# S5 output stage: per-group PSUM layout for the y accumulation, row-tiled state matmuls, and the GELU readers that follow

A Trainium2 kernel in raw Bass, reviewed for correctness before it was run.

## The reference

~~~python
import math
import jax, jax.numpy as jnp
from jax import lax
import numpy as np
D_MODEL = 1024
BATCH = 1
SEQ = 256
DEPTH = 2
CONV_WIDTH = D_MODEL // 2
CONV_HEAD_DIM = 64
N_CONV_HEADS = CONV_WIDTH // CONV_HEAD_DIM
CONV_K = 3
SSM_WIDTH = D_MODEL - CONV_WIDTH
SSM_GROUP = 16
SSM_GROUPS = SSM_WIDTH // SSM_GROUP
SSM_STATE = 64
MIX_WIDTH = CONV_WIDTH + SSM_WIDTH
IN_COLS = 3 * CONV_WIDTH + SSM_WIDTH
D_FF = ((8 * D_MODEL // 3 + 127) // 128) * 128
PLE_DIM = 256
EPS = 1e-6
DT_MIN = 1e-3
DT_MAX = 1e-1
kernel_name = "hymba_style_conv_s5_macaron_trunk"
def rmsnorm(x, g):
    xf = x.astype(jnp.float32)
    xf = xf * lax.rsqrt(jnp.mean(xf * xf, axis=-1, keepdims=True) + EPS)
    return (xf * g.astype(jnp.float32)).astype(x.dtype)
def swiglu(u, w_gate, w_up, w_down):
    return (jax.nn.silu(u @ w_gate) * (u @ w_up)) @ w_down
def short_conv_group(z_b, z_c, z_v, conv_w, conv_b):
    v = z_c * z_v
    rhs = conv_w.astype(v.dtype)[:, None, :]
    y = lax.conv_general_dilated(
        v, rhs, window_strides=(1,), padding=[(CONV_K - 1, 0)],
        dimension_numbers=("NWC", "WIO", "NWC"), feature_group_count=CONV_WIDTH)
    return z_b * (y + conv_b.astype(v.dtype))
def s5_group(u_s, A_re, A_im, B_re, B_im, C_re, C_im, D, log_dt, glu_w, glu_b):
    f32 = jnp.float32
    bsz, L, _ = u_s.shape
    u = u_s.astype(f32).reshape(bsz, L, SSM_GROUPS, SSM_GROUP)
    ar, ai = A_re.astype(f32), A_im.astype(f32)
    dt = jnp.exp(log_dt.astype(f32))[:, None]
    mag = jnp.exp(ar * dt)
    ph = ai * dt
    lb_re, lb_im = mag * jnp.cos(ph), mag * jnp.sin(ph)
    nr, ni = lb_re - 1.0, lb_im
    den = ar * ar + ai * ai
    f_re = (nr * ar + ni * ai) / den
    f_im = (ni * ar - nr * ai) / den
    br, bi = B_re.astype(f32), B_im.astype(f32)
    bb_re = f_re[..., None] * br - f_im[..., None] * bi
    bb_im = f_re[..., None] * bi + f_im[..., None] * br
    bu_re = jnp.einsum("blgh,gph->blgp", u, bb_re)
    bu_im = jnp.einsum("blgh,gph->blgp", u, bb_im)
    a_re = jnp.broadcast_to(lb_re[None, None], (1, L, SSM_GROUPS, SSM_STATE))
    a_im = jnp.broadcast_to(lb_im[None, None], (1, L, SSM_GROUPS, SSM_STATE))
    def combine(e1, e2):
        a1r, a1i, b1r, b1i = e1
        a2r, a2i, b2r, b2i = e2
        return (a1r * a2r - a1i * a2i,
                a1r * a2i + a1i * a2r,
                a2r * b1r - a2i * b1i + b2r,
                a2r * b1i + a2i * b1r + b2i)
    _, _, h_re, h_im = lax.associative_scan(combine, (a_re, a_im, bu_re, bu_im), axis=1)
    y = (jnp.einsum("blgp,ghp->blgh", h_re, C_re.astype(f32))
         - jnp.einsum("blgp,ghp->blgh", h_im, C_im.astype(f32))
         + D.astype(f32) * u)
    y = y.reshape(bsz, L, SSM_WIDTH)
    zg = jax.nn.gelu(y)
    out = zg * jax.nn.sigmoid(zg @ glu_w.astype(f32) + glu_b.astype(f32))
    return out.astype(u_s.dtype)
def setup_inputs(seed: int = 0) -> dict:
    key = jax.random.key(seed)
    ks = iter(jax.random.split(key, 40))
    nrm = lambda shape, s: jax.random.normal(next(ks), shape, jnp.float32) * s
    gain = lambda shape: 1.0 + nrm(shape, 0.02)
    n = jnp.arange(SSM_STATE, dtype=jnp.float32)
    log_dt = jax.random.uniform(next(ks), (DEPTH, SSM_GROUPS), jnp.float32,
                                math.log(DT_MIN), math.log(DT_MAX))
    return {
        "x": nrm((BATCH, SEQ, D_MODEL), 1.0),
        "p": nrm((DEPTH, BATCH, SEQ, PLE_DIM), 1.0),
        "ffn1_norm": gain((DEPTH, D_MODEL)),
        "ffn1_w_gate": nrm((DEPTH, D_MODEL, D_FF), D_MODEL ** -0.5),
        "ffn1_w_up": nrm((DEPTH, D_MODEL, D_FF), D_MODEL ** -0.5),
        "ffn1_w_down": nrm((DEPTH, D_FF, D_MODEL), D_FF ** -0.5),
        "mix_norm": gain((DEPTH, D_MODEL)),
        "w_in": nrm((DEPTH, D_MODEL, IN_COLS), D_MODEL ** -0.5),
        "conv_w": nrm((DEPTH, CONV_K, CONV_WIDTH), CONV_K ** -0.5),
        "conv_b": nrm((DEPTH, CONV_WIDTH), 0.02),
        "ssm_A_re": -0.5 + nrm((DEPTH, SSM_GROUPS, SSM_STATE), 0.01),
        "ssm_A_im": math.pi * n + nrm((DEPTH, SSM_GROUPS, SSM_STATE), 0.01),
        "ssm_B_re": nrm((DEPTH, SSM_GROUPS, SSM_STATE, SSM_GROUP), (2 * SSM_GROUP) ** -0.5),
        "ssm_B_im": nrm((DEPTH, SSM_GROUPS, SSM_STATE, SSM_GROUP), (2 * SSM_GROUP) ** -0.5),
        "ssm_C_re": nrm((DEPTH, SSM_GROUPS, SSM_GROUP, SSM_STATE), (2 * SSM_STATE) ** -0.5),
        "ssm_C_im": nrm((DEPTH, SSM_GROUPS, SSM_GROUP, SSM_STATE), (2 * SSM_STATE) ** -0.5),
        "ssm_D": nrm((DEPTH, SSM_GROUPS, SSM_GROUP), 1.0),
        "ssm_log_dt": log_dt,
        "glu_w": nrm((DEPTH, SSM_WIDTH, SSM_WIDTH), SSM_WIDTH ** -0.5),
        "glu_b": nrm((DEPTH, SSM_WIDTH), 0.02),
        "conv_out_norm": gain((DEPTH, CONV_WIDTH)),
        "ssm_out_norm": gain((DEPTH, SSM_WIDTH)),
        "w_out": nrm((DEPTH, MIX_WIDTH, D_MODEL), MIX_WIDTH ** -0.5),
        "ffn2_norm": gain((DEPTH, D_MODEL)),
        "ffn2_w_gate": nrm((DEPTH, D_MODEL, D_FF), D_MODEL ** -0.5),
        "ffn2_w_up": nrm((DEPTH, D_MODEL, D_FF), D_MODEL ** -0.5),
        "ffn2_w_down": nrm((DEPTH, D_FF, D_MODEL), D_FF ** -0.5),
        "ple_norm": gain((DEPTH, D_MODEL)),
        "ple_w_gate": nrm((DEPTH, D_MODEL, D_MODEL), D_MODEL ** -0.5),
        "ple_w_proj": nrm((DEPTH, PLE_DIM, D_MODEL), PLE_DIM ** -0.5),
        "final_norm": gain((D_MODEL,)),
    }
def reference(x, p, ffn1_norm, ffn1_w_gate, ffn1_w_up, ffn1_w_down, mix_norm, w_in,
              conv_w, conv_b, ssm_A_re, ssm_A_im, ssm_B_re, ssm_B_im, ssm_C_re, ssm_C_im,
              ssm_D, ssm_log_dt, glu_w, glu_b, conv_out_norm, ssm_out_norm, w_out,
              ffn2_norm, ffn2_w_gate, ffn2_w_up, ffn2_w_down, ple_norm, ple_w_gate,
              ple_w_proj, final_norm):
    h = x
    for i in range(DEPTH):
        h = h + 0.5 * swiglu(rmsnorm(h, ffn1_norm[i]), ffn1_w_gate[i], ffn1_w_up[i], ffn1_w_down[i])
        z = rmsnorm(h, mix_norm[i]) @ w_in[i]
        z_b = z[..., :CONV_WIDTH]
        z_c = z[..., CONV_WIDTH:2 * CONV_WIDTH]
        z_v = z[..., 2 * CONV_WIDTH:3 * CONV_WIDTH]
        z_s = z[..., 3 * CONV_WIDTH:]
        y_a = short_conv_group(z_b, z_c, z_v, conv_w[i], conv_b[i])
        y_s = s5_group(z_s, ssm_A_re[i], ssm_A_im[i], ssm_B_re[i], ssm_B_im[i],
                       ssm_C_re[i], ssm_C_im[i], ssm_D[i], ssm_log_dt[i], glu_w[i], glu_b[i])
        y = jnp.concatenate([rmsnorm(y_a, conv_out_norm[i]), rmsnorm(y_s, ssm_out_norm[i])], axis=-1)
        h = h + y @ w_out[i]
        h = h + 0.5 * swiglu(rmsnorm(h, ffn2_norm[i]), ffn2_w_gate[i], ffn2_w_up[i], ffn2_w_down[i])
        gate = jax.nn.sigmoid(rmsnorm(h, ple_norm[i]) @ ple_w_gate[i])
        h = h + (p[i] @ ple_w_proj[i]) * gate
    return rmsnorm(h, final_norm)
_drawn_inputs = setup_inputs
def setup_inputs(seed=0):
    import zlib
    import numpy as np
    out = dict(_drawn_inputs(seed))
    spreads = {}
    factors = {'ffn1_norm': 4.585,
     'conv_b': 4.423,
     'ssm_A_re': 200.0,
     'glu_b': 8.0,
     'conv_out_norm': 19.386,
     'ssm_out_norm': 18.548,
     'ffn2_norm': 7.444,
     'ple_norm': 200.0,
     'final_norm': 21.328,
     'ssm_A_im': 29.952,
     'ssm_B_re': 40.648,
     'ssm_B_im': 41.416,
     'ssm_C_re': 40.936,
     'ssm_C_im': 41.152,
     'ssm_log_dt': 33.232}
    for name, (base, spread) in spreads.items():
        noise = np.random.default_rng([zlib.crc32(name.encode()), seed]).standard_normal(out[name].shape)
        drawn = base * np.exp(spread * noise) if base else spread * noise
        out[name] = __import__('jax').numpy.asarray(drawn.astype(out[name].dtype))
    for name, factor in factors.items():
        out[name] = (out[name] * factor).astype(out[name].dtype)
    return out
~~~

## The kernel before

This version passed the check below.

Parts that the change does not touch are left out, as marked.

~~~python
import math
from contextlib import ExitStack
import concourse.bass as bass
from concourse import mybir
F32 = mybir.dt.float32
F32R = mybir.dt.float32r
I32 = mybir.dt.int32
ALU = mybir.AluOpType
ACT = mybir.ActivationFunctionType
P = 128
D = 1024
SEQ = 256
DEPTH = 2
NT = SEQ // P
KD = D // P
CW = D // 2
NCH = CW // P
FF = 2816
FC = 256
NFC = FF // FC
PLE = 256
EPS = 1e-6
UNIT = 2048
SLOTS = 3
T = 4
NCK = SEQ // T
NB = 16
GRP = 16
ST = 64
U_FFN1 = 0
U_IN = U_FFN1 + 3 * NFC
U_GLU = U_IN + 8
U_WOUT_A0 = U_GLU + 1
U_WOUT_A1 = U_WOUT_A0 + 1
U_WOUT_S = U_WOUT_A1 + 1
U_FFN2 = U_WOUT_S + 2
U_PROJ = U_FFN2 + 3 * NFC
U_GATE = U_PROJ + 1
UNITS = U_GATE + 4
assert UNITS % SLOTS == 0 and UNITS == 84
IN_COLS = [1536, 1792, 512, 1024, 768, 1280, 0, 256]
V_NORM = [0, 8, 16, 24]
V_CW, V_CB, V_GB, V_GA, V_GS = 32, 44, 48, 52, 56
V_AR, V_AI, V_LDT, V_D = 60, 76, 96, 112
LOG2E = 1.4426950408889634
LN2_HI, LN2_LO = 0.693359375, -2.12194440e-4
ROUND = 12582912.0
# ... lines 48 to 50 left out
GELU_C = math.sqrt(2 / math.pi)
UA = 8
DVE_LINKS = 6
NPV = 13
NBC = 5
NB_B = 2
ACC = (2, 3, 4, 5)
SIDE_BANKS = (0, 1, 6, 7)
GLU_BANKS = (6, 7, 0, 1)
E_BANKS = ((6, 7, 2, 3), (6, 7, 3, 5))
EA = (0, 2)
STAT = (256, 0)
TURNED = (2, 3, 7)
def trunk(nc, x, p, ffn1_norm, ffn1_w_gate, ffn1_w_up, ffn1_w_down, mix_norm, w_in, conv_w, conv_b,
# ... lines 65 to 67 left out
    with ExitStack() as ctx:
        def sb(name, shape, dt=F32):
            return ctx.enter_context(nc.sbuf_tensor(name, shape, dt))
        def sem(name):
            return ctx.enter_context(nc.semaphore(name))
        ps = ctx.enter_context(nc.psum_tensor("ps", [P, 8, 512], F32))
# ... lines 74 to 106 left out
        hTb = hTf[:].rearrange("p k (t n) -> p t k n", t=NT)
        hidden_ps = lambda: ps[:, 6, :].rearrange("p (k n) -> p k n", k=2)
        u4 = bufB[:, :].rearrange("p (b c) -> p b c", b=NB)
        bufA = sb("bufA", [P, 2048])
        pp = bufA[:, :].rearrange("p (t n) -> p t n", t=NT)
# ... lines 112 to 114 left out
        sqy = bufA[:, 0:1024].rearrange("p (i n) -> p i n", i=NCH)
        t1 = bufA[:, 0:1024]
        cy = bufA[:, 1024:2048].rearrange("p (i n) -> p i n", i=NCH)
        vv = sb("vv", [P, NCH, SEQ + 2])
        ctmp = sb("ctmp", [P, SEQ])
        pvec0 = ctmp[:, 0:P]
        rsb = ctmp
        Gr = sb("Gr", [P, NB, T + 1, 32])
        Gi = sb("Gi", [P, NB, T + 1, 32])
        taps = sb("taps", [P, NB, P])
        kc = sb("kc", [P, NB, 32])
        dtmp = pnat[:].rearrange("p t d -> p (t d)").rearrange("p (b c) -> p b c", b=NB)
        cosT = sb("cosT", [P, NB, NCK])
        sinT = sb("sinT", [P, NB, NCK])
        decay = sb("decay", [P, NB, NCK])
        regE = sb("regE", [P, 4096])
        Er = regE[:, 0:2048].rearrange("p (b s c) -> p b s c", b=NB, s=T)
        Ei = regE[:, 2048:4096].rearrange("p (b s c) -> p b s c", b=NB, s=T)
        Sr = regE[:, 0:1024].rearrange("p (b c) -> p b c", b=NB)
        Si = regE[:, 1024:2048].rearrange("p (b c) -> p b c", b=NB)
        zr, zi = regE[:, 2048:2560], regE[:, 2560:3072]
        za, zb = regE[:, 3072:3584], regE[:, 3584:4096]
        regT = sb("regT", [P, 4096])
        ETr = regT[:, 0:2048].rearrange("p (b c) -> p b c", b=NB)
        ETi = regT[:, 2048:4096].rearrange("p (b c) -> p b c", b=NB)
        th = regT[:, 2048:3072]
        zgT = regT[:, 3072:4096].rearrange("p (i n) -> p i n", i=NCH)
        cnat = regT[:, 0:1024].rearrange("p (r q d c) -> p r q d c", r=2, q=4, d=2)
        br = regT[:, 1024:1280].rearrange("p (b h) -> p b h", b=NB)
        bi = regT[:, 1280:1536].rearrange("p (b h) -> p b h", b=NB)
        cr = regT[:, 1536:1792].rearrange("p (b h) -> p b h", b=NB)
        nci = regT[:, 1792:2048].rearrange("p (b h) -> p b h", b=NB)
        bbr = regT[:, 2048:2304].rearrange("p (b h) -> p b h", b=NB)
        bbi = regT[:, 2304:2560].rearrange("p (b h) -> p b h", b=NB)
        pa = regT[:, 2560:3072].rearrange("p (b h) -> p b h", b=NB)
        pb = regT[:, 3072:3584].rearrange("p (b h) -> p b h", b=NB)
        kcf = kc[:].rearrange("p b c -> p (b c)")
        u4q = bufB[:, :].rearrange("p (i q c) -> p i q c", i=NCH, q=4)
        yq = ps[:, 6:8, :].rearrange("p h (k q c) -> p h q k c", k=T, q=4)
        zgq = zgT.rearrange("p (h e) (c k) -> p h k e c", h=2, k=T)
        thv = th.rearrange("p (i n) -> p i n", i=NCH)
        ld = [sem(f"ld{s}") for s in range(SLOTS)]
        first_ld, second_ld, b_ld = sem("first_ld"), sem("second_ld"), sem("b_ld")
        wh_done, wl_half, wl_done, wt_used = sem("wh_done"), sem("wl_half"), sem("wl_done"), sem("wt_used")
        x_ld = [sem(f"x_ld{t}") for t in range(NT)]
        vec0_ld, vec_ld, bc_ld, fin_ld, stored = (sem(n) for n in ("vec0_ld", "vec_ld", "bc_ld", "fin_ld", "stored"))
        consts = sem("consts")
        pv_full, pvt_ps, pvt_done = sem("pv_full"), sem("pvt_ps"), sem("pvt_done")
        pvt0_ps, pvt0_done = sem("pvt0_ps"), sem("pvt0_done")
        x_ready = sem("x_ready")
        xt_ps, tg_done, uh_done, ul_done = sem("xt_ps"), sem("tg_done"), sem("uh_done"), sem("ul_done")
        ssq_done, rs_done = sem("ssq_done"), sem("rs_done")
        gu_t0, sil_done, hid_done, down_t0 = sem("gu_t0"), sem("sil_done"), sem("hid_done"), sem("down_t0")
        ht_turned, hh_done, hl_done, acc_t0 = sem("ht_turned"), sem("hh_done"), sem("hl_done"), sem("acc_t0")
        ct_ps, ct_done, pt_ps, pth_done = sem("ct_ps"), sem("ct_done"), sem("pt_ps"), sem("pth_done")
        ptl_done, hgb_done = sem("ptl_done"), sem("hgb_done")
        ssm_ready, et_ps, et_done = sem("ssm_ready"), sem("et_ps"), sem("et_done")
        etd_done = sem("etd_done")
        kt_ps, kt_done = sem("kt_ps"), sem("kt_done")
        kc_ps, kc_done, kc_full, taps_done = sem("kc_ps"), sem("kc_done"), sem("kc_full"), sem("taps_done")
        rsx_done, ems_done, z_out, u4a_done, u4d_done = (
            sem("rsx_done"), sem("ems_done"), sem("z_out"), sem("u4a_done"), sem("u4d_done"))
        diag_done, rsb_ps, rsb_done, us_done = sem("diag_done"), sem("rsb_ps"), sem("rsb_done"), sem("us_done")
        c_out, cv_done = sem("c_out"), sem("cv_done")
        dl_ps, rot_in, scan_done, rot_out, s_done, y_ps = (
            sem("dl_ps"), sem("rot_in"), sem("scan_done"), sem("rot_out"), sem("s_done"), sem("y_ps"))
        convd_done, sq_done, sqs_done, st_ps, msy_done, rsy_done = (
            sem("convd_done"), sem("sq_done"), sem("sqs_done"), sem("st_ps"), sem("msy_done"),
            sem("rsy_done"))
        yh_done, yl_done, xa_done = sem("yh_done"), sem("yl_done"), sem("xa_done")
        ysq_done, cub_done, tanh_done, zg_done = sem("ysq_done"), sem("cub_done"), sem("tanh_done"), sem("zg_done")
        zt_ps, ze_done, zgh_done, zgl_done, s0_done = (
            sem("zt_ps"), sem("ze_done"), sem("zgh_done"), sem("zgl_done"), sem("s0_done"))
# ... lines 188 to 191 left out
        PER_SLOT = UNITS // SLOTS
        FFN_BASE = (U_FFN1, U_FFN2)
# ... lines 194 to 205 left out
        def _(sp):
# ... lines 207 to 209 left out
            first = raw[:, 0, :].rearrange("p (k g c) -> p k g c", k=4, g=2)
            for g, w in enumerate((ffn1_w_gate, ffn1_w_up)):
                sp.dma_start(first[:, 0:2, g, :],
                             w[0, 0:2 * P, 0:FC].rearrange("(k p) c -> p k c", p=P)).then_inc(first_ld, 16)
            def unit(l, n, slot, halves):
                sp.wait_ge(wl_done, l * UNITS + n + 1)
                sp.sem_inc(passed, 1)
                for dst, src in halves:
                    sp.dma_start(dst, src).then_inc(ld[slot], 16)
            def rows(slot, w2d, row):
                v = w2d[bass.ds(row, 2 * P), :].rearrange("(k p) n -> p k n", p=P)
                return [(raw[:, slot, k * D:(k + 1) * D], v[:, k, :]) for k in range(2)]
            def gate_up(slot, wg, wu, col, part):
                dst = raw[:, slot, :].rearrange("p (k g c) -> p k g c", k=4, g=2)
                return [(dst[:, :, g, :], w[part * 512:(part + 1) * 512, bass.ds(col, FC)].rearrange("(k p) c -> p k c", p=P))
                        for g, w in enumerate((wg, wu))]
            def ffn(l, base, wg, wu, wd, then=None, later=None, middle=None, after=None):
                def chunk(i, parts):
# ... lines 228 to 230 left out
                def back(i):
                    slot = (base + 1) % SLOTS
                    unit(l, i * 3 + (base + 1), slot, rows(slot, wd, (i - 1) * FC))
                for part in range(2):
                    slot = (base + part) % SLOTS
                    halves = gate_up(slot, wg, wu, 0, part)
                    if l == 0 and base + part < 2:
                        if part == 1:
                            sp.dma_start(xres[:, 1, :], x[0, P:2 * P, :]).then_inc(x_ld[1], 16)
# ... lines 240 to 242 left out
                    unit(l, base + part, slot, halves)
                if l == 0 and base == U_FFN1:
                    vectors(0)
                    sp.wait_ge(ld[0], 32)
# ... lines 247 to 322 left out
        def _(act):
# ... lines 324 to 350 left out
            def last_squares(q):
                act.wait_ge(x_ready, DEPTH * 16 + 16 + q + 1)
                nc.scalar.activation(vv[:, 2 * (q % 2):2 * (q % 2) + 2, 2:SEQ + 2],
                                     xres[:, q // 2, (q % 2) * 512:(q % 2) * 512 + 512].rearrange("p (i n) -> p i n", i=2),
                                     ACT.Square, scale=1.0 / 32, accum_out=ssqf[:, q:q + 1]).then_inc(ssq_done, 1)
            def norm_H(l, m, q):
                t, h, turn = q // 2, q % 2, norm_turn(l, m, q)
# ... lines 358 to 398 left out
            def silus(l, f, i, unit_b, between=None):
                for t in range(NT):
                    if t == 1 and between:
                        between()
                    if t == 0:
# ... lines 404 to 408 left out
            def hidden_H(l, f, i):
                act.wait_ge(ht_turned, l * (2 * NFC) + i + (f * NFC + 1))
                src = hidden_ps()
                if not (isinstance(i, int) and i == 0):
                    act.wait_ge(wt_used, used(l, i * 3 + (FFN_BASE[f] + 1)))
                    src = hTf[:]
# ... lines 415 to 439 left out
            def ffn(l, f):
# ... lines 441 to 446 left out
                if l + f == 0:
                    silus(0, 0, 0, 1, lambda: split_at(0, 2))
                    split_at(0, 3)
                else:
                    silus(l, f, 0, base + 1, between)
                if f == 1 and l + 1 < DEPTH:
                    vectors_turned(l + 1, 0)
                def step(i):
                    hidden_H(l, f, i - 1)
                    for part in range(3):
# ... lines 457 to 459 left out
                        split(l, i * 3 + u, u % SLOTS, i + (u // SLOTS + 1))
                        if part == 0 and f == 0 and isinstance(i, int):
                            c_turned(l, 0)
                            c_turned(l, 1)
# ... lines 464 to 468 left out
            def split_y(l, k, gain):
                src = (cy, zgT)[k]
                if k == 0:
                    act.wait_ge(wt_used, used(l, U_IN + 7))
                for i in range(NCH):
                    if k == 0 and i % 2 == 0:
                        act.wait_ge(z_out, l * 4 + (3 + i // 2))
                    elif i % 2 == 0:
                        act.wait_ge(yy_done, l * 2 + (i // 2 + 1))
                    nc.scalar.activation(uH[:, y_at(k, i), :], src[:, i, :], ACT.Copy,
                                         scale=pvT[:, l, gain + i:gain + i + 1]).then_inc(yh_done, 1)
                if k == 1:
                    act.wait_ge(msy_done, l * 2 + 1)
                nc.scalar.activation(sqy, src, ACT.Square).then_inc(sq_done, 1)
            def mixer(l):
                def drive_in(h):
                    act.wait_ge(us_done, l * 2 + (h + 1))
                    for n in range(UA):
                        s, q = n % 4, n // 4
                        nc.scalar.activation(u4q[32 * s:32 * s + 32, 2 * h:2 * h + 2, q, :], zq[32 * q:32 * q + 32, h, :, :, s],
                                             ACT.Copy).then_inc(u4a_done, 1)
                def place_taps(k):
                    for s in range(T - k):
                        nc.scalar.activation(taps[32 * s:32 * s + 32, :, 32 * (s + k):32 * (s + k) + 32],
                                             kc[32 * (3 - k):32 * (3 - k) + 32], ACT.Copy).then_inc(taps_done, 1)
                def conv_first(i):
                    act.wait_ge(z_out, l * 4 + (i // 2 + 1))
                    nc.scalar.activation(cy[:, i, :], vv[:, i, 2:SEQ + 2], ACT.Identity,
                                         scale=pvT[:, l, V_CW + NCH * 2 + i:V_CW + NCH * 2 + i + 1],
                                         bias=pvT[:, l, V_CB + i:V_CB + i + 1]).then_inc(cv_done, 1)
                def y_squares(h):
                    act.wait_ge(y_ps, l * 2 + (h + 1))
                    nc.scalar.activation(t1[:, 512 * h:512 * h + 512], ps[:, 6 + h, :], ACT.Square).then_inc(ysq_done, 1)
                def gelu_tanh(h):
                    at = slice(512 * h, 512 * h + 512)
                    act.wait_ge(cub_done, l * 2 + (h + 1))
                    nc.scalar.activation(th[:, at], t1[:, at], ACT.Tanh, scale=GELU_C).then_inc(tanh_done, 1)
                def gelu_evac(h):
                    act.wait_ge(zt_ps, l * 2 + (h + 1))
                    nc.scalar.activation(zgq[:, h], ps[:, 2 + h, :].rearrange("p (k e c) -> p k e c", k=T, e=2),
                                         ACT.Copy, scale=0.5).then_inc(ze_done, 1)
                def gelu_H(h):
                    act.wait_ge(ze_done, l * 2 + (h + 1))
                    if h == 1:
                        act.wait_ge(wt_used, used(l, U_IN + 7))
                    dst = hTH[:] if h == 0 else uH[:, NCH + 2:NCH + 4, :]
                    nc.scalar.activation(dst, zgT[:, 2 * h:2 * h + 2, :], ACT.Copy).then_inc(zgh_done, 1)
                drive_in(0)
                E_turned(l, 1, 2)
                act.wait_ge(ul_done, l * 16 + 8)
                act.wait_ge(rsb_done, l * 2 + 1)
                nc.scalar.activation(rsb2, rsb[:], ACT.Square).then_inc(rsb_done, 1)
                split_at(l, U_IN + 3)
                act.wait_ge(kc_full, l + 1)
                place_taps(0)
                drive_in(1)
                split_at(l, U_IN + 4)
                place_taps(1)
                place_taps(2)
                place_taps(3)
                act.wait_ge(pvt_done, l + 1)
                nc.scalar.activation(hgb[:], pvT[:, l, V_GB:V_GB + NCH], ACT.Copy, scale=0.5).then_inc(hgb_done, 1)
                split_at(l, U_IN + 5)
# ... lines 532 to 561 left out
            def embedding(l):
# ... lines 563 to 569 left out
                def gate(q):
                    if q == 0:
                        act.wait_ge(acc_t0, l * 5 + 5)
                    if q == 2 and l + 1 == DEPTH:
                        act.wait_ge(last_half, 1)
                    elif q >= 2:
# ... lines 576 to 630 left out
        def _(dve):
# ... lines 632 to 714 left out
            def ffn(l, f):
# ... lines 716 to 725 left out
                def params_L():
                    dve.wait_ge(pth_done, l + 1)
                    nc.vector.tensor_tensor(pTL[:], ps[:, TURNED[2], :].rearrange("p (k n) -> p k n", k=2),
                                            pTH[:].bitcast(F32), ALU.subtract).then_inc(ptl_done, 1)
                def step(i, turned=True, params=False):
                    hidden_L(l, f, i - 1)
                    for part in range(3):
# ... lines 733 to 737 left out
                        split(l, i * 3 + u, u % SLOTS)
                        if part == 0 and params:
                            params_L()
                step(1, params=f == 0)
                with dve.Fori(2, NFC - 1) as i:
                    step(i)
                step(NFC - 1, turned=False)
                for t in range(NT):
                    dve.wait_ge(hh_done, l * (2 * NFC + 2) + (f * (NFC + 1) + NFC + t))
# ... lines 747 to 767 left out
            def v_evac(l, h):
                dve.wait_ge(wt_used, used(l, U_IN + 3 + 2 * h))
                dve.wait_ge(c_out, l * 2 + (h + 1))
                i = slice(2 * h, 2 * h + 2)
                nc.vector.tensor_tensor(vv[:, i, 2:SEQ + 2], ps[:, 1, :].rearrange("p (i n) -> p i n", i=2), cy[:, i, :],
                                        ALU.mult).then_inc(z_out, 1)
            def b_evac(l, h):
                dve.wait_ge(wt_used, used(l, U_IN + 6 + h))
                dve.wait_ge(convd_done, l * 4 + 2 * (h + 1))
                i = slice(2 * h, 2 * h + 2)
                nc.vector.tensor_tensor(cy[:, i, :], ps[:, h, :].rearrange("p (i n) -> p i n", i=2), cy[:, i, :],
                                        ALU.mult).then_inc(z_out, 1)
            def tables(h):
                cs = slice(8 * h, 8 * h + 8)
                return [a[:, cs, :].rearrange("p b c -> p (b c)") for a in (cosT, sinT, decay)]
            def rotate_in(l, h):
# ... lines 784 to 800 left out
            def rotate_out(l, h):
                cs = slice(8 * h, 8 * h + 8)
                co, si = cosT[:, cs, 0:NCK - 1], sinT[:, cs, 0:NCK - 1]
                sr, si_ = Sr[:, cs, 1:NCK], Si[:, cs, 1:NCK]
                vr, vi, va, vb = (a.rearrange("p (b c) -> p b c", b=8)[:, :, 0:NCK - 1] for a in (zr, zi, za, zb))
                dve.wait_ge(scan_done, l * 4 + (2 * h + 2))
                for o, a, b in ((sr, vr, co), (va, vi, si), (si_, vi, co), (vb, vr, si)):
                    nc.vector.tensor_tensor(o, a, b, ALU.mult).then_inc(rot_out, 1)
                dve.wait_ge(rot_out, l * 8 + (4 * h + 2))
                nc.vector.tensor_tensor(sr, sr, va, ALU.subtract).then_inc(s_done, 1)
                dve.wait_ge(rot_out, l * 8 + (4 * h + 4))
                nc.vector.tensor_tensor(si_, si_, vb, ALU.add).then_inc(s_done, 1)
            def rest_y(l, k, gain):
                src = (cy, zgT)[k]
                for i in range(NCH):
                    dve.wait_ge(yh_done, l * 8 + (4 * k + i + 1))
                    nc.vector.scalar_tensor_tensor(uL[:, y_at(k, i), :], src[:, i, :], pvT[:, l, gain + i:gain + i + 1],
                                                   uH[:, y_at(k, i), :].bitcast(F32), ALU.mult, ALU.subtract).then_inc(yl_done, 1)
            def mean_y(l, k):
                dve.wait_ge(st_ps, l * 2 + (k + 1))
                mean = ps[:, 2 * k, STAT[k]:STAT[k] + NT]
                if k == 0:
                    dve.wait_ge(ems_done, l + 1)
                    nc.vector.scalar_tensor_tensor(ms_y[:, 0, :], mean, 1.0 / CW, ms[:], ALU.mult, ALU.add).then_inc(msy_done, 1)
                else:
                    nc.vector.tensor_scalar(ms_y[:, 1, :], mean, 1.0 / CW, 4 * EPS, ALU.mult, ALU.add).then_inc(msy_done, 1)
            def conv(l, i):
                cw = lambda j: pvT[:, l, V_CW + NCH * j + i:V_CW + NCH * j + i + 1]
                o = cy[:, i, :]
                dve.wait_ge(cv_done, l * 4 + (i + 1))
                link(l, nc.vector.scalar_tensor_tensor(o, vv[:, i, 1:SEQ + 1], cw(1), o, ALU.mult, ALU.add))
                nc.vector.scalar_tensor_tensor(o, vv[:, i, 0:SEQ], cw(0), o, ALU.mult, ALU.add).then_inc(convd_done, 1)
            def mixer(l):
                def cubic(h):
                    at = t1[:, 512 * h:512 * h + 512]
                    dve.wait_ge(ysq_done, l * 2 + (h + 1))
                    link(l, nc.vector.tensor_scalar(at, at, 0.044715, 1.0, ALU.mult, ALU.add))
                    nc.vector.tensor_tensor(at, ps[:, 6 + h, :], at, ALU.mult).then_inc(cub_done, 1)
                def gelu(h):
                    at = t1[:, 512 * h:512 * h + 512]
                    dve.wait_ge(tanh_done, l * 2 + (h + 1))
                    nc.vector.scalar_tensor_tensor(at, th[:, 512 * h:512 * h + 512], 1.0,
                                                   ps[:, 6 + h, :], ALU.add, ALU.mult).then_inc(zg_done, 1)
                def gelu_L(h):
                    dve.wait_ge(zgh_done, l * 2 + (h + 1))
                    at = (slice(None), slice(NCH + 2, NCH + 4))
                    high, low = (hTH[:], hTL[:]) if h == 0 else (uH[at], uL[at])
                    nc.vector.tensor_tensor(low, zgT[:, 2 * h:2 * h + 2, :], high.bitcast(F32),
                                            ALU.subtract).then_inc(zgl_done, 1)
                scaled_u(l, 0)
                E_turned(l, 1, 1)
                drive_in(l, 0)
                E_turned(l, 1, 3)
                split_at(l, U_IN + 3)
                rotate_in(l, 0)
                scaled_u(l, 1)
                drive_in(l, 1)
                scan(l, 0)
                split_at(l, U_IN + 4)
                rotate_out(l, 0)
                rotate_in(l, 1)
                c_evac(l, 0)
                v_evac(l, 0)
                split_at(l, U_IN + 5)
                scan(l, 1)
                rotate_out(l, 1)
                c_evac(l, 1)
                cubic(0)
                split_at(l, U_IN + 6)
                gelu(0)
                conv(l, 0)
                conv(l, 1)
                split_at(l, U_IN + 7)
# ... lines 874 to 946 left out
            def weighted(q):
                if q == 0:
                    dve.wait_ge(fin_ld, 16)
                t, at = q // 2, slice(512 * (q % 2), 512 * (q % 2) + 512)
                dve.wait_ge(x_ready, DEPTH * 16 + 16 + q + 1)
                nc.vector.tensor_tensor(pp[:, t, at], xres[:, t, at], regT[:, at], ALU.mult).then_inc(fin_x, 1)
# ... lines 953 to 982 left out
        def _(pool):
# ... lines 984 to 1035 left out
            def spread_steps(l):
                pool.wait_ge(pool_link, links[0])
                pool.wait_ge(vec_ld, (l + 1) * (16 * NPV))
                g.tensor_copy(pvec[V_LDT:V_LDT + NB, :].rearrange("b (g p) -> b g p", g=2),
                              ldt[V_LDT:V_LDT + NB, :].unsqueeze(2).to_broadcast([NB, 2, ST])).then_inc(pv_full, 1)
            def setup_E(l):
                pool.wait_ge(pvt_done, l + 1)
# ... lines 1043 to 1199 left out
        def _(pe):
# ... lines 1201 to 1286 left out
            def turn_tile0(l, m):
                q0 = 4 if m in (1, 2) else 5
                return {q0: lambda: turn_x(l, m, 0), q0 + 1: lambda: turn_x(l, m, 1)}
            def down(l, f, i, n, slot, first=False, **more):
                pe.wait_ge(hl_done, l * (2 * NFC + 2) + i + (f * (NFC + 1) + 1))
                rows2(l, n, hTH, hTL, 0, ACC, first, False, slot=slot, **more)
            def last_down(l, f):
                done = l * (2 * NFC + 2) + (f + 1) * (NFC + 1)
                pe.wait_ge(hl_done, done - 1)
                rows2(l, FFN_BASE[f] + 3 * NFC - 1, hTH, hTL, 0, ACC, False, True, say_t0=acc_t0,
                      beside=[turn_tile0(l, (1, 3)[f])], between=lambda: pe.wait_ge(hl_done, done))
            def turn_hidden(l, f, i):
                pe.wait_ge(hid_done, l * (4 * NFC) + i * 2 + (f * 2 * NFC + 2))
# ... lines 1300 to 1341 left out
            def ffn(l, f):
# ... lines 1343 to 1348 left out
                for t in range(NT):
                    pe.wait_ge(hid_done, l * (4 * NFC) + (f * 2 * NFC + t + 1))
                    gate_up_tile((base + 2) % SLOTS, 0, t)
                    if f == 1 and t == 1 and l + 1 < DEPTH:
                        turn_vectors(l + 1)
                turn_hidden(l, f, 0)
# ... lines 1355 to 1370 left out
                n = base + 3 * i + 1
                down(l, f, i - 1, n, n % SLOTS, say_t0=down_t0, between=lambda: turn_hidden(l, f, i))
                last_down(l, f)
            def w_in_unit(l, j, between=None):
# ... lines 1375 to 1389 left out
                for i in range(2):
                    if i == 1 and between:
                        between()
                    for k in range(KD):
                        c = slice(i * P, (i + 1) * P)
                        last = mm3(ps[:, j % 2, i * SEQ:(i + 1) * SEQ], w[:, k, c], r[:, k, c], uH[:, k, :], uL[:, k, :],
                                   k == 0, k == KD - 1)
                last.then_inc(wt_used, 1)
            def turn_E(l, r, b):
                if r == 1 and b == 0:
                    pe.wait_ge(et_done, l * 4 + 1)
                elif r == 1 and b < 3:
                    pe.wait_ge(etd_done, l * 4 + b)
                elif r == 1:
# ... lines 1404 to 1409 left out
                last.then_inc(et_ps, 1)
            def spread_scale(l):
                pe.wait_ge(tg_done, l * 16 + 8)
                pe.wait_ge(diag_done, l * 2 + 2)
                for t in range(NT):
                    last = mul(ps[:, 4, t * P:(t + 1) * P], ones[:], diag[:, t, :], start=True, stop=True)
                last.then_inc(rsb_ps, 1)
            def stats(l, k):
                pe.wait_ge(sqs_done, l * 2 + (k + 1))
                for t in range(NT):
                    last = mul(ps[:, 2 * k, STAT[k] + t:STAT[k] + t + 1], sqy[:, 0, t * P:(t + 1) * P], ones[:, 0:1], start=True, stop=True)
                last.then_inc(st_ps, 1)
            def mixer(l):
                def drive(h):
                    pe.wait_ge(u4a_done, l * (2 * UA) + UA * (h + 1))
                    pe.wait_ge(u4d_done, l * (2 * (16 - UA)) + (16 - UA) * (h + 1))
                    pe.wait_ge(rsb_done, l * 2 + 1)
                    pe.wait_ge(et_done, l * 4 + (3 + h))
                    pe.wait_ge(etd_done, l * 4 + (3 + h))
                    for b in range(8 * h, 8 * h + 8):
                        c = slice(NCK * (b % 8), NCK * (b % 8) + NCK)
                        mul(ps[:, 2 + h, c], ETr[:, b, :], u4[:, b, :], start=True, stop=True)
                        last = mul(ps[:, 4 + h, c], ETi[:, b, :], u4[:, b, :], start=True, stop=True)
                    last.then_inc(dl_ps, 1)
                def outputs(h):
                    if h == 0:
                        pe.wait_ge(taps_done, l * 10 + 10)
                    pe.wait_ge(s0_done, l * 2 + 2)
                    pe.wait_ge(s_done, l * 4 + 2 * (h + 1))
                    for q in range(4):
                        for n in range(3):
                            for e in range(2):
                                b = 4 * (2 * h + e) + q
                                states, table = ((u4[:, b, :], taps[:, b, :].rearrange("p (k c) -> p k c", k=T)),
                                                 (Sr[:, b, :], Gr[:, b, 1:T + 1, :]),
                                                 (Si[:, b, :], Gi[:, b, 1:T + 1, :]))[n]
                                last = mul(yq[64 * e:64 * e + 64, h, q], states, table,
                                           start=n == 0, stop=n == 2)
                    last.then_inc(y_ps, 1)
                def turn_y(h):
                    pe.wait_ge(zg_done, l * 2 + (h + 1))
                    for k in range(T):
                        last = nc.tensor.transpose(ps[:, 2 + h, P * k:P * k + P], t1[:, 512 * h + P * k:512 * h + P * k + P], ident[:])
                    last.then_inc(zt_ps, 1)
                pe.wait_ge(ssm_ready, l * 2 + 1)
                pe.wait_ge(ptl_done, l + 2)
                for r in range(4):
                    tap_round(l, r)
                turn_x(l, 1, 2)
                turn_x(l, 1, 3)
                for b in range(4):
                    turn_E(l, 0, b)
                turn_taps(l)
                w_in_unit(l, 0)
                spread_scale(l)
                for b in range(4):
                    turn_E(l, 1, b)
                w_in_unit(l, 1, lambda: drive(0))
                w_in_unit(l, 2)
                drive(1)
                w_in_unit(l, 3)
                outputs(0)
                w_in_unit(l, 4)
                w_in_unit(l, 5)
                outputs(1)
                w_in_unit(l, 6)
                turn_y(0)
                turn_y(1)
                w_in_unit(l, 7)
                take(l, U_GLU)
                pe.wait_ge(zg_done, l * 2 + 2)
                w = wH[:, U_GLU % SLOTS, :].rearrange("p (k c) -> p k c", k=NCH)
                r = wL[:, U_GLU % SLOTS, :].rearrange("p (k c) -> p k c", k=NCH)
                for h in range(2):
                    pe.wait_ge(zgl_done, l * 2 + (h + 1))
                    for i in range(NCH):
                        if h == 0 and i >= 2:
                            pe.wait_ge(z_out, l * 4 + (i + 1))
                        for k in range(2 * h, 2 * h + 2):
                            c = slice(i * P, (i + 1) * P)
                            high, low = (hTH[:, k, :], hTL[:, k, :]) if h == 0 else (uH[:, NCH + k, :], uL[:, NCH + k, :])
                            last = mm3(ps[:, GLU_BANKS[i], 0:SEQ], w[:, k, c], r[:, k, c], high, low, k == 0, k == NCH - 1)
                        if h == 1 and i == 1:
                            last.then_inc(glu_h0, 1)
                last.then_inc(wt_used, 1)
                pe.wait_ge(yl_done, l * 8 + 2)
                rows2(l, U_WOUT_A0, uH, uL, 0, ACC, True, False)
                pe.wait_ge(th2_done, l * 4 + 4)
                stats(l, 0)
                pe.wait_ge(yl_done, l * 8 + 4)
                rows2(l, U_WOUT_A1, uH, uL, 2, ACC, False, True, say_t0=acc_t0)
                pe.wait_ge(msy_done, l * 2 + 1)
                pe.wait_ge(yl_done, l * 8 + 6)
                rows2(l, U_WOUT_S, uH, uL, y_at(1, 0), SIDE_BANKS, True, False)
                pe.wait_ge(xa_done, l * 4 + 4)
                stats(l, 1)
                pe.wait_ge(yl_done, l * 8 + 8)
                rows2(l, U_WOUT_S + 1, uH, uL, y_at(1, 2), SIDE_BANKS, False, True, say_t0=acc_t0,
                      beside=[turn_tile0(l, 2)])
            def embedding(l):
                if l + 1 < DEPTH:
                    pe.wait_ge(pvt_done, l + 2)
                rows2(l, U_PROJ, pTH, pTL, 0, SIDE_BANKS, True, True,
                      between=lambda: (turn_x(l, 3, 2), turn_x(l, 3, 3)))
                pe.wait_ge(ul_done, l * 16 + 14)
                rows2(l, U_GATE, uH, uL, 0, ACC, True, False, between=lambda: pe.wait_ge(ul_done, l * 16 + 16))
                rows2(l, U_GATE + 1, uH, uL, 2, ACC, False, False)
                pe.wait_ge(pp_done, l * 4 + 4)
                turned = {5: lambda: (turn_x(l + 1, 0, 0), turn_x(l + 1, 0, 1))} if l + 1 < DEPTH else {}
                if l + 1 == DEPTH:
                    for j in (2, 3):
                        take(l, U_GATE + j)
                        last = rows_tile((U_GATE + j) % SLOTS, uH, uL, 2 * j, ACC, 0, False, j == 3)
                    last.then_inc(acc_t0, 1)
                    for h in range(2):
                        for j in (2, 3):
                            for k in range(2):
                                at = (slice(None), 2 * j + k, slice(P, 2 * P))
                                slot, w = (U_GATE + j) % SLOTS, slice(D * k + 512 * h, D * k + 512 * h + 512)
                                last = mm3(ps[:, ACC[2 + h], :], uH[at], uL[at], wH[:, slot, w], wL[:, slot, w],
                                           False, j == 3 and k == 1)
                        if h == 0:
                            last.then_inc(last_half, 1)
                    last.then_inc(wt_used, 2)
                    return
                for t in range(NT):
                    for j in (2, 3):
                        n = U_GATE + j
                        if t == 0:
                            take(l, n)
                        last = rows_tile(n % SLOTS, uH, uL, 2 * j, ACC, t, False, j == 3, [turned] if j == 3 else ())
                        if t == 1:
                            last.then_inc(wt_used, 1)
                        elif j == 3:
                            last.then_inc(acc_t0, 1)
            def warm(count):
                for _ in range(count):
                    mul(ps[:, 6, 0:P], ident[:], ident[:], start=True, stop=True)
            warm(5)
            pe.wait_ge(vec0_ld, 16)
# ... lines 1550 to 1558 left out
_INS = ["x", "p", "ffn1_norm", "ffn1_w_gate", "ffn1_w_up", "ffn1_w_down", "mix_norm", "w_in", "conv_w", "conv_b",
# ... lines 1560 to 1562 left out
def kernel(**inputs):
# ... lines 1564 to 1569 left out
    for name in _INS:
        a = _np.ascontiguousarray(inputs[name])
        arrays[f"in_{name}_dram"] = a
        args.append(nc.dram_tensor(f"in_{name}_dram", a.shape, _mybir.dt.from_np(a.dtype), kind="ExternalInput").ap())
    args.append(nc.dram_tensor("out_0_dram", (1, SEQ, D), F32, kind="ExternalOutput").ap())
# ... lines 1575 to 1578 left out
~~~

## The change

Each state block holds two groups of 64 states, and the gain tables are block-diagonal, so a full 128-row contraction spends half its work on zeros. The change splits the state products into 64-row matmuls, one per group, so that four tiles of the PE array (row group g, column half e) can work side by side. To keep the two row tiles out of one PSUM bank, group g goes to bank 6+g and the halves h share each bank as columns 0:256 and 256:512. The square, cubic and GELU steps read the new layout, and the GELU step writes `t1` back in the old order so the transposes are untouched.

~~~diff
--- before.py
+++ after.py
@@ -149,9 +149,11 @@
         pa = regT[:, 2560:3072].rearrange("p (b h) -> p b h", b=NB)
         pb = regT[:, 3072:3584].rearrange("p (b h) -> p b h", b=NB)
         kcf = kc[:].rearrange("p b c -> p (b c)")
         u4q = bufB[:, :].rearrange("p (i q c) -> p i q c", i=NCH, q=4)
-        yq = ps[:, 6:8, :].rearrange("p h (k q c) -> p h q k c", k=T, q=4)
+        yq = ps[:, 6:8, :].rearrange("p g (h k q c) -> p g h q k c", h=2, k=T, q=4)
+        yg = lambda h: ps[:, 6:8, 256 * h:256 * h + 256]
+        by_group = lambda a: a.rearrange("p (g x) -> p g x", g=2)
         zgq = zgT.rearrange("p (h e) (c k) -> p h k e c", h=2, k=T)
         thv = th.rearrange("p (i n) -> p i n", i=NCH)
         ld = [sem(f"ld{s}") for s in range(SLOTS)]
         first_ld, second_ld, b_ld = sem("first_ld"), sem("second_ld"), sem("b_ld")
@@ -497,9 +499,9 @@
                                          scale=pvT[:, l, V_CW + NCH * 2 + i:V_CW + NCH * 2 + i + 1],
                                          bias=pvT[:, l, V_CB + i:V_CB + i + 1]).then_inc(cv_done, 1)
                 def y_squares(h):
                     act.wait_ge(y_ps, l * 2 + (h + 1))
-                    nc.scalar.activation(t1[:, 512 * h:512 * h + 512], ps[:, 6 + h, :], ACT.Square).then_inc(ysq_done, 1)
+                    nc.scalar.activation(by_group(t1[:, 512 * h:512 * h + 512]), yg(h), ACT.Square).then_inc(ysq_done, 1)
                 def gelu_tanh(h):
                     at = slice(512 * h, 512 * h + 512)
                     act.wait_ge(cub_done, l * 2 + (h + 1))
                     nc.scalar.activation(th[:, at], t1[:, at], ACT.Tanh, scale=GELU_C).then_inc(tanh_done, 1)
@@ -834,14 +836,17 @@
                 def cubic(h):
                     at = t1[:, 512 * h:512 * h + 512]
                     dve.wait_ge(ysq_done, l * 2 + (h + 1))
                     link(l, nc.vector.tensor_scalar(at, at, 0.044715, 1.0, ALU.mult, ALU.add))
-                    nc.vector.tensor_tensor(at, ps[:, 6 + h, :], at, ALU.mult).then_inc(cub_done, 1)
+                    nc.vector.tensor_tensor(by_group(at), yg(h), by_group(at), ALU.mult).then_inc(cub_done, 1)
                 def gelu(h):
                     at = t1[:, 512 * h:512 * h + 512]
                     dve.wait_ge(tanh_done, l * 2 + (h + 1))
-                    nc.vector.scalar_tensor_tensor(at, th[:, 512 * h:512 * h + 512], 1.0,
-                                                   ps[:, 6 + h, :], ALU.add, ALU.mult).then_inc(zg_done, 1)
+                    for g in range(2):
+                        last = nc.vector.scalar_tensor_tensor(at.rearrange("p (x g c) -> p g x c", g=2, c=GRP)[:, g],
+                                                              th[:, 512 * h + 256 * g:512 * h + 256 * g + 256].rearrange("p (x c) -> p x c", c=GRP), 1.0,
+                                                              yg(h)[:, g].rearrange("p (x c) -> p x c", c=GRP), ALU.add, ALU.mult)
+                    last.then_inc(zg_done, 1)
                 def gelu_L(h):
                     dve.wait_ge(zgh_done, l * 2 + (h + 1))
                     at = (slice(None), slice(NCH + 2, NCH + 4))
                     high, low = (hTH[:], hTL[:]) if h == 0 else (uH[at], uL[at])
@@ -1436,16 +1441,20 @@
                         pe.wait_ge(taps_done, l * 10 + 10)
                     pe.wait_ge(s0_done, l * 2 + 2)
                     pe.wait_ge(s_done, l * 4 + 2 * (h + 1))
                     for q in range(4):
-                        for n in range(3):
+                        for g in range(2):
                             for e in range(2):
                                 b = 4 * (2 * h + e) + q
-                                states, table = ((u4[:, b, :], taps[:, b, :].rearrange("p (k c) -> p k c", k=T)),
-                                                 (Sr[:, b, :], Gr[:, b, 1:T + 1, :]),
-                                                 (Si[:, b, :], Gi[:, b, 1:T + 1, :]))[n]
-                                last = mul(yq[64 * e:64 * e + 64, h, q], states, table,
-                                           start=n == 0, stop=n == 2)
+                                table = taps[:, b, :].rearrange("p (k c) -> p k c", k=T)[:, :, GRP * g:GRP * g + GRP]
+                                mul(yq[64 * e:64 * e + 64, g, h, q], u4[:, b, :], table, start=q == 0, stop=False)
+                    for q in range(4):
+                        for n, (states, gains) in enumerate(((Sr, Gr), (Si, Gi))):
+                            for e in range(2):
+                                for g in range(2):
+                                    b, rows = 4 * (2 * h + e) + q, slice(ST * g, ST * g + ST)
+                                    last = mul(yq[64 * e:64 * e + 64, g, h, q], states[rows, b, :],
+                                               gains[rows, b, 1:T + 1, GRP * g:GRP * g + GRP], start=False, stop=q == 3 and n == 1)
                     last.then_inc(y_ps, 1)
                 def turn_y(h):
                     pe.wait_ge(zg_done, l * 2 + (h + 1))
                     for k in range(T):
~~~

## The check

The check is the build for the chip, then a run in the instruction-level simulator with its race detector on. The run must end, and the outputs must be finite and agree with the reference within bounds. The ways it can end:

A. it passes
B. a data race: two accesses to the same memory (SBUF, PSUM or DRAM) that nothing orders, a PSUM bank conflict among them
C. a semaphore race: a wait that different increments can meet, or an increment or clear that is not ordered with a wait and can change what the wait sees
D. deadlock or hang: instructions wait on each other for ever, whether the build finds the cycle, the simulator stops, or the run times out
E. NaN or inf turns up in an output or on the way
F. wrong values: finite, but they differ from the reference by more than the check allows
G. a read of memory that was never written or still holds another tile's data, or an access out of bounds
H. the build refuses the kernel: no space, an operand or instruction that the hardware rules do not allow, or a check of the builder such as low-precision accumulation
I. the chip stops the program with an error

## The review, before the run

**Shapes and layout.** `yq` now has c = 512/(2·4·4) = 16, and `yq[64e:64e+64, g, h, q]` is [64, 4, 16]. The tap table slice is [128, 4, 16] and the gain slice is [64, 4, 16], so the operands match. `states[rows, b, :]` and `gains[rows, ...]` both start at partition 64g, a legal row tile. `y_squares` and `cubic` keep the order (g, k, q, c). `gelu` writes column 32x + 16g + c with x = (k q), which is the old (k q c32) order, so `turn_y` and `zgq` hold. Dropping the off-diagonal rows only drops zeros.

**Accumulation bits.** `start=q == 0` fires once for each (g, e), that is, for each bank 6+g and its two quadrants. The Trainium skill's PSUM page says this clears the bits of the whole bank on those quadrants, not the data. Taps for q = 1..3 therefore overwrite, and the state products add. The start for h=1 clears the bits of the h=0 columns, but nothing accumulates there again. Safe.

**PE against PE.** Among the state matmuls, row tile g writes only bank 6+g, so two 64-row tiles never share a bank. Safe.

**Earlier and later users of banks 6 and 7.** `outputs(0)` now touches bank 7 sooner than before. Its earlier users there include the E transposes and `params_L`. `drive(1)` waits for `et_done` and `etd_done` at l·4+4, and the mixer opens with `ptl_done`. GLU writes these banks only after `pe.wait_ge(zg_done, l * 2 + 2)`. Safe.

**Readers of h=0 against the writer of h=1.** This is the doubtful place. Before, h=0 lived in bank 6 and h=1 in bank 7, so PE could fill one while ACT and DVE read the other. Now `yg(0)` is `ps[:, 6:8, 0:256]`, and `outputs(1)` writes columns 256:512 of the same two banks on all 128 partitions.

- PE runs `outputs(0)`, units 4 and 5, then `outputs(1)`. The waits there are `s0_done` and `s_done >= l*4+4`.
- The second `s_done` pair comes from `rotate_out(l, 1)`. DVE runs that before `c_evac(l, 1)`, `cubic(0)`, `split_at(l, U_IN + 6)` and `gelu(0)`.
- Unit 5 needs the U_IN+5 split, which is earlier still on DVE.
- The first PE wait in the visible code that covers `gelu(0)` is `zg_done >= l*2+1` in `turn_y(0)`, after `outputs(1)` and unit 6.

So no visible wait orders `y_squares(0)`, `cubic(0)` or `gelu(0)` before `outputs(1)`. Overlap in time is likely too. `cubic(0)` follows `c_evac(l, 1)`, which evacuates unit 4. `gelu(0)` then sits behind a whole weight split, while PE needs only unit 5 to reach `outputs(1)`.

The bytes are disjoint, but the skill's PSUM page counts a PE write and a DVE or ACT access to one bank and quadrant as a collision even at disjoint columns. The old code appears to respect this: `stats(l, 0)` uses columns 256:258 of bank 0, away from the GLU columns, and still waits for `th2_done` l·4+4. `y_squares(1)` on ACT can also meet `gelu(0)` on DVE in these banks.

**Signalling of `gelu`.** Two DVE writes now share one increment: only `last` carries `zg_done`. The counts still match (one per h, waits at l·2+1 and l·2+2). It relies on DVE completing in order. Elsewhere in the shown code, DVE and ACT operations each carry their own increment (`taps_done` counts 10, `u4a_done` counts 8). This is a second, weaker suspicion of the same kind.

**In-place use of `t1`.** `gelu` does not read `t1`, and `tanh_done` covers the ACT read of it. `cubic` keeps its `link`. Safe.

**Numerics.** The sums run over the same terms, so the difference is negligible.

Least trust: `outputs(1)` writing banks 6 and 7 while the h=0 readers are still in them. Adding a wait on `zg_done` l·2+1 before `outputs(1)`, or giving h its own banks, would close it.

A 0.25, B 0.65, C 0.01, D 0.01, E 0.01, F 0.03, G 0.02, H 0.02, I 0.00

Forecast: B.

## The result

The version failed with a data race.

~~~text
PsumBankConflict: PSUM bank conflict (core 0): PE WRITE(ps) and the earlier Activation READ(ps) both use PSUM bank 6, partitions 0-31, and nothing orders them: the earlier instruction is Activation instruction #173 and engine PE is only synchronized with Activation instructions through #168. Two engines may not access one 2048-byte PSUM bank within the same 32-partition quadrant at the same time, reads included and whether or not their bytes overlap (here partitions 0-127 on Activation and 0-63 on PE): the bank is one single-ported RAM per partition and the hardware does not arbitrate. On trn2 the NEFF runs to completion and NRT reports TRAINIUM_NC_ERROR_TYPE_PSUM_COLLISION (NRT_EXEC_COMPLETED_WITH_ERR, code 1004), a colliding read can return corrupted data and a colliding Activation or DVE write is mostly dropped; measured for every pairing of a PE write, an Activation read or write and a DVE read or write in one block, clean across quadrants and across banks. Order the two with a semaphore wait, or put them on different banks. (neuron-cc's scheduler fences such pairs, in a pass concourse does not run; Tile serializes the accesses to each PSUM bank.)
Prior Instruction I-777 : ACT Activation wait:S[y_ps]>=1 out=[dt.float32@bufA_set:[[2048, 128], [1, 512]]] in=[dt.float32@ps_set+3072:[[4096, 128], [512, 2], [1, 256]], 0, 1, 0] func=ActivationFunctionType.Square  update:S[ysq_done]++1
Current Instruction I-4834 :  PE Matmult wait:S[s_done]>=4 out=[dt.float32@ps_set+3328:[[4096, 64], [64, 4], [1, 16]]] in=[dt.float32@taps_set+1024:[[2048, 128], [32, 4], [1, 16]], dt.float32@bufB_set+512:[[1024, 128], [1, 64]]] start_tensor_calc=True stop_tensor_calc=False tile_size=(128, 64) tile_position=(0, 0) 
~~~

## The repair

A later version passed the same check. Against the failing version:

~~~diff
--- before.py
+++ after.py
@@ -144,20 +144,20 @@
         bi = regT[:, 1280:1536].rearrange("p (b h) -> p b h", b=NB)
         cr = regT[:, 1536:1792].rearrange("p (b h) -> p b h", b=NB)
         nci = regT[:, 1792:2048].rearrange("p (b h) -> p b h", b=NB)
         bbr = regT[:, 2048:2304].rearrange("p (b h) -> p b h", b=NB)
         bbi = regT[:, 2304:2560].rearrange("p (b h) -> p b h", b=NB)
         pa = regT[:, 2560:3072].rearrange("p (b h) -> p b h", b=NB)
         pb = regT[:, 3072:3584].rearrange("p (b h) -> p b h", b=NB)
         kcf = kc[:].rearrange("p b c -> p (b c)")
         u4q = bufB[:, :].rearrange("p (i q c) -> p i q c", i=NCH, q=4)
-        yq = ps[:, 6:8, :].rearrange("p g (h k q c) -> p g h q k c", h=2, k=T, q=4)
-        yg = lambda h: ps[:, 6:8, 256 * h:256 * h + 256]
+        yg = lambda h: (ps[:, 6:8, 0:256], ps[:, 2:5:2, 0:256])[h]
+        yq = lambda h: yg(h).rearrange("p g (k q c) -> p g q k c", k=T, q=4)
         by_group = lambda a: a.rearrange("p (g x) -> p g x", g=2)
         zgq = zgT.rearrange("p (h e) (c k) -> p h k e c", h=2, k=T)
         thv = th.rearrange("p (i n) -> p i n", i=NCH)
         ld = [sem(f"ld{s}") for s in range(SLOTS)]
         first_ld, second_ld, b_ld = sem("first_ld"), sem("second_ld"), sem("b_ld")
         wh_done, wl_half, wl_done, wt_used = sem("wh_done"), sem("wl_half"), sem("wl_done"), sem("wt_used")
         x_ld = [sem(f"x_ld{t}") for t in range(NT)]
         vec0_ld, vec_ld, bc_ld, fin_ld, stored = (sem(n) for n in ("vec0_ld", "vec_ld", "bc_ld", "fin_ld", "stored"))
         consts = sem("consts")
@@ -501,19 +501,19 @@
                 def y_squares(h):
                     act.wait_ge(y_ps, l * 2 + (h + 1))
                     nc.scalar.activation(by_group(t1[:, 512 * h:512 * h + 512]), yg(h), ACT.Square).then_inc(ysq_done, 1)
                 def gelu_tanh(h):
                     at = slice(512 * h, 512 * h + 512)
                     act.wait_ge(cub_done, l * 2 + (h + 1))
                     nc.scalar.activation(th[:, at], t1[:, at], ACT.Tanh, scale=GELU_C).then_inc(tanh_done, 1)
                 def gelu_evac(h):
                     act.wait_ge(zt_ps, l * 2 + (h + 1))
-                    nc.scalar.activation(zgq[:, h], ps[:, 2 + h, :].rearrange("p (k e c) -> p k e c", k=T, e=2),
+                    nc.scalar.activation(zgq[:, h], ps[:, 3 + 2 * h, :].rearrange("p (k e c) -> p k e c", k=T, e=2),
                                          ACT.Copy, scale=0.5).then_inc(ze_done, 1)
                 def gelu_H(h):
                     act.wait_ge(ze_done, l * 2 + (h + 1))
                     if h == 1:
                         act.wait_ge(wt_used, used(l, U_IN + 7))
                     dst = hTH[:] if h == 0 else uH[:, NCH + 2:NCH + 4, :]
                     nc.scalar.activation(dst, zgT[:, 2 * h:2 * h + 2, :], ACT.Copy).then_inc(zgh_done, 1)
                 drive_in(0)
                 E_turned(l, 1, 2)
@@ -1440,31 +1440,31 @@
                     if h == 0:
                         pe.wait_ge(taps_done, l * 10 + 10)
                     pe.wait_ge(s0_done, l * 2 + 2)
                     pe.wait_ge(s_done, l * 4 + 2 * (h + 1))
                     for q in range(4):
                         for g in range(2):
                             for e in range(2):
                                 b = 4 * (2 * h + e) + q
                                 table = taps[:, b, :].rearrange("p (k c) -> p k c", k=T)[:, :, GRP * g:GRP * g + GRP]
-                                mul(yq[64 * e:64 * e + 64, g, h, q], u4[:, b, :], table, start=q == 0, stop=False)
+                                mul(yq(h)[64 * e:64 * e + 64, g, q], u4[:, b, :], table, start=q == 0, stop=False)
                     for q in range(4):
                         for n, (states, gains) in enumerate(((Sr, Gr), (Si, Gi))):
                             for e in range(2):
                                 for g in range(2):
                                     b, rows = 4 * (2 * h + e) + q, slice(ST * g, ST * g + ST)
-                                    last = mul(yq[64 * e:64 * e + 64, g, h, q], states[rows, b, :],
+                                    last = mul(yq(h)[64 * e:64 * e + 64, g, q], states[rows, b, :],
                                                gains[rows, b, 1:T + 1, GRP * g:GRP * g + GRP], start=False, stop=q == 3 and n == 1)
                     last.then_inc(y_ps, 1)
                 def turn_y(h):
                     pe.wait_ge(zg_done, l * 2 + (h + 1))
                     for k in range(T):
-                        last = nc.tensor.transpose(ps[:, 2 + h, P * k:P * k + P], t1[:, 512 * h + P * k:512 * h + P * k + P], ident[:])
+                        last = nc.tensor.transpose(ps[:, 3 + 2 * h, P * k:P * k + P], t1[:, 512 * h + P * k:512 * h + P * k + P], ident[:])
                     last.then_inc(zt_ps, 1)
                 pe.wait_ge(ssm_ready, l * 2 + 1)
                 pe.wait_ge(ptl_done, l + 2)
                 for r in range(4):
                     tap_round(l, r)
                 turn_x(l, 1, 2)
                 turn_x(l, 1, 3)
                 for b in range(4):
                     turn_E(l, 0, b)
~~~

## Which parts matter

Each of these was run through the same check:

- only the part of the repair at lines 510 to 510 (from `nc.scalar.activation(zgq[:, h], ps[:, 2 + h, :].rearrange("p (k e c) -`) of the failing version: failed with a data race, as before
- only the part of the repair at lines 1461 to 1461 (from `last = nc.tensor.transpose(ps[:, 2 + h, P * k:P * k + P], t1[:, 512 * `) of the failing version: failed with a data race, as before
- the repair without its part at lines 510 to 510 (from `nc.scalar.activation(zgq[:, h], ps[:, 2 + h, :].rearrange("p (k e c) -`) of the failing version: failed with a data race ("PsumBankConflict: PSUM bank conflict (core 0): DVE READ(ps) and the earlier Activation READ(ps) both use PSUM bank 2, partitions 0-31, and nothing orders them: the earlier instruction is Activation instruction #183 and engine DVE is only synchronized with Activation instructions through #178. Two engines may not access one 2048-byte PSUM bank within the same 32-partition quadrant at the same time, reads included and whether or not their bytes overlap (here partitions 0-127 on Activation and 0-127 on DVE): the bank is one single-ported RAM per partition a")
- the repair without its part at lines 1461 to 1461 (from `last = nc.tensor.transpose(ps[:, 2 + h, P * k:P * k + P], t1[:, 512 * `) of the failing version: failed with a data race, as before

## Why

The fault is the new placement of the halves in PSUM. In the earlier version `yq = ps[:, 6:8, :].rearrange("p h (k q c) -> p h q k c", k=T, q=4)` gave half h the whole of bank 6+h. After the change, group g selects the bank and h only a column range: `yg = lambda h: ps[:, 6:8, 256 * h:256 * h + 256]`. Both halves now occupy banks 6 and 7, but the semaphore waits were left as they were.

The message can be decoded exactly.

- **The read.** It starts at `ps_set+3072` = 6·512 and spans two banks of 256 columns. It waits for `y_ps` ≥ 1 and writes 512 elements at the start of `bufA_set`. That is `y_squares(0)` in layer 0.
- **The write.** It starts at `ps_set+3328` = 6·512 + 256, and its table is at `taps_set+1024` = block 8 = 4·(2·1+0)+0. It waits for `s_done` ≥ 4. That is the first matmul of `outputs(1)` in layer 0: q=0, g=0, e=0, partitions 0-63.

PE runs `outputs(0)`, units 4 and 5, then `outputs(1)`. The visible waits in `outputs(1)` are on `s0_done` and `s_done`. The `s_done` increments of the second half come from `rotate_out(l, 1)`, which DVE issues before `c_evac(l, 1)` and `cubic(0)`. The DVE wait on `ysq_done` is inside `cubic(0)`, so reaching `s_done` ≥ 4 does not tell PE that the square has finished. The tool agrees: PE is synchronized with Activation through #168, and the reader is #173. The columns are disjoint, but the rule goes by bank and quadrant.

The cure is the new address of half 1: `yg = lambda h: (ps[:, 6:8, 0:256], ps[:, 2:5:2, 0:256])[h]`, with `yq` built from it. Half 0 stays in banks 6 and 7 and half 1 goes to banks 2 and 4, so `outputs(1)` no longer touches what ACT and DVE read for half 0. The two groups of a half still have separate banks. Banks 2 and 4 are free by then, as far as the printed code shows: `drive(0)` filled them, and DVE runs `rotate_in(l, 0)`, whose body is left out, before the `rotate_out(l, 1)` whose `s_done` PE awaits. The accesses are really separated; the check is not merely silenced. The changed matmul lines only adapt to `yq` being a function.

The other two edits follow from the move, and the runs show that each is needed.

- `turn_y` used banks 2 and 3. Left there, `turn_y(0)` would write all of bank 2, where half 1 now lives, while waiting only for `zg_done` of half 0. The run without this edit still raced; its message is not printed, so the exact pair is not known: `turn_y(1)` writing bank 3, which the moved `gelu_evac(0)` then reads, is a second candidate.
- `gelu_evac` must read where the transposes land, `ps[:, 3 + 2 * h, :]`. Without that edit, an ACT read and a DVE read meet in bank 2. The ACT side is most likely `gelu_evac(0)`, against `cubic(1)` or `gelu(1)`: `cubic(1)` waits for `ysq_done`, so `y_squares(1)` is ordered before it.

Either edit alone leaves `yg` as it was, and the race remains in both runs.

The matmul split into 64-row tiles, the `start=q == 0` scheme, `by_group`, and the two-part `gelu` with one increment survive unchanged in the passing version. They are not the fault, though the split is what led to the new layout.

The evidence does not settle whether the failing version would also have raced `outputs(1)` against `cubic(0)` or `gelu(0)`, or `y_squares(1)` against `gelu(0)`. No visible wait forbids these, but the run stopped at the first conflict. A wait on `zg_done` l·2+1 before `outputs(1)` would order them too (not run).

## On a chip

Yes, if the two accesses overlap in time. The Trainium skill's PSUM page reports that a PE write and a ScalarE read in one bank and quadrant raise PSUM_COLLISION even at disjoint columns, with mostly wrong data for the reader and status 1004 at the end of the run. Whether they overlap in this kernel on a chip was not run.

## The review in hindsight

The forecast was right, and for the reason the tool gave. The deciding step was to ask which bank each half used before and after, and then to search PE's instruction order for a wait covering the half-0 readers: "no visible wait orders `y_squares(0)`, `cubic(0)` or `gelu(0)` before `outputs(1)`". Placing `rotate_out(l, 1)` ahead of `cubic(0)` in the DVE code showed why `s_done` could not serve as that wait. Applying the rule by bank and quadrant, not by column, turned the gap into a failure.

Of the two cures it proposed, giving h its own banks is what the repair does. It left out that moving half 1 into bank 2, which the transposes used, would also call for moving the transposes and their evacuation.

The suspicion about `gelu` carrying one increment for two DVE writes was unfounded for this check: those lines are unchanged in the version that passed.

## What to carry to other kernels

When a change swaps which index picks the PSUM bank and which picks the columns, list again every engine that touches each bank: disjoint columns do not separate engines, as the PSUM page states and the simulator's detector enforced here. A double buffer that was safe because its halves lay in different banks loses that protection once they share one: look for a wait that orders each half's readers against the other half's writer, and where there is none, add one or change the banks. When a buffer is then moved to another bank, check that bank's other users and their readers as well: here the transposes and their evacuation moved too, and leaving out either of those edits brought a data race.
